# A change to a kernel

A Trainium2 kernel in Tile for eight cores. Each change is traced through the code before it is run; then its result is given, and at the end why.

## The inputs

From the reference program:

~~~python
D_MODEL = 2048
BATCH = 1
SEQ = 256
DEPTH = 1
MIX_WIDTH = D_MODEL
RWKV_HEAD_DIM = 64
RWKV_WIDTH = MIX_WIDTH // 2
RWKV_HEADS = RWKV_WIDTH // RWKV_HEAD_DIM
DECAY_LORA = 64
AAA_LORA = 64
GATE_LORA = 160
DIFF_HEAD_DIM = 64
DIFF_V_DIM = 2 * DIFF_HEAD_DIM
DIFF_WIDTH = MIX_WIDTH // 2
DIFF_HEADS = DIFF_WIDTH // DIFF_V_DIM
DIFF_QK_WIDTH = 2 * DIFF_HEADS * DIFF_HEAD_DIM
Q_BLOCK = 128
ROPE_THETA = 10000.0
D_FF = ((8 * D_MODEL // 3 + 255) // 256) * 256
N_BRANCHES = 2
NORM_EPS = 1e-6
RWKV_GN_EPS = 64e-5
SUBLN_EPS = 1e-5
RWKV_SEG_SIZES = (RWKV_WIDTH, RWKV_WIDTH, RWKV_WIDTH, DECAY_LORA, DECAY_LORA, AAA_LORA, AAA_LORA, GATE_LORA)
RWKV_COLS = sum(RWKV_SEG_SIZES)
DIFF_COLS = 2 * DIFF_QK_WIDTH + DIFF_WIDTH
GATE_COLS = N_BRANCHES * D_MODEL
IN_COLS = RWKV_COLS + DIFF_COLS + GATE_COLS
kernel_name = 'hybrid_rwkv7_diffattn_macaron_encoder'
~~~

The reference program's inputs, by name, type and shape, before any split over the cores:

~~~text
x: bfloat16 [1, 256, 2048]
ffn1_pre_g: bfloat16 [1, 2048]
ffn1_w_gu: bfloat16 [1, 2048, 11264]
ffn1_w_down: bfloat16 [1, 5632, 2048]
ffn1_post_g: bfloat16 [1, 2048]
mix_pre_g: bfloat16 [1, 2048]
w_in: bfloat16 [1, 2048, 10656]
mu_prev: bfloat16 [1, 3488]
mu_next: bfloat16 [1, 3488]
w0: bfloat16 [1, 2, 1024]
w_up: bfloat16 [1, 2, 64, 1024]
a0: bfloat16 [1, 2, 1024]
a_up: bfloat16 [1, 2, 64, 1024]
g_up: bfloat16 [1, 160, 1024]
k_k: bfloat16 [1, 1024]
k_a: bfloat16 [1, 1024]
r_k: bfloat16 [1, 16, 64]
gn_w: bfloat16 [1, 1024]
gn_b: bfloat16 [1, 1024]
lambda_q1: bfloat16 [1, 64]
lambda_k1: bfloat16 [1, 64]
lambda_q2: bfloat16 [1, 64]
lambda_k2: bfloat16 [1, 64]
subln_g: bfloat16 [1, 128]
w_branch_a: bfloat16 [1, 1024, 2048]
w_branch_b: bfloat16 [1, 1024, 2048]
w_out: bfloat16 [1, 2048, 2048]
mix_post_g: bfloat16 [1, 2048]
ffn2_pre_g: bfloat16 [1, 2048]
ffn2_w_gu: bfloat16 [1, 2048, 11264]
ffn2_w_down: bfloat16 [1, 5632, 2048]
ffn2_post_g: bfloat16 [1, 2048]
~~~

## The kernel

This version passes the check below. Parts that the changes do not touch are left out, as marked.

~~~python
import math
import numpy as np
import ml_dtypes
import concourse.bass as bass
import concourse.tile as tile
from concourse import mybir
from concourse.expressions import smin
BF = mybir.dt.bfloat16
F32 = mybir.dt.float32
A = mybir.AluOpType
AF = mybir.ActivationFunctionType
G8 = [list(range(8))]
DFF = 5632
FC = 704
RW = 3488
TH = math.exp(-0.5)
def input_shard_spec():
    c8 = ("core_a", "core_b", "hbm")
    return {
        "ffn1_w_down": (None, c8, None),
        "ffn2_w_down": (None, c8, None),
        "w_out": (None, c8, None),
# ... lines 23 to 34 left out
    }
def _bf(a):
    return np.ascontiguousarray(a.astype(ml_dtypes.bfloat16))
def _consts():
    p = np.arange(128)
    ident = np.eye(128)
    ones = np.full((128, 128), 1.0 / 2048)
    e16 = (p[:, None] % 16 == np.arange(16)[None, :]).astype(np.float64)
    early = _bf(np.concatenate([ident, ones, e16], 1))
    hblk = (p[:, None] // 64 == p[None, :] // 64).astype(np.float64)
    cen = np.eye(128) - hblk / 64
    perm = np.zeros((128, 128))
    for m in range(128):
        if m % 64 < 32:
            perm[m + 32, m] = -1
        else:
            perm[m - 32, m] = 1
    half = 32
    inv = (10000.0 ** (-np.arange(half, dtype=np.float32) / half)).astype(np.float32)
    ang = np.arange(256, dtype=np.float32)[None, :] * inv[p % 32][:, None]
    cos, sin = np.cos(ang), np.sin(ang)
    hs, s = p // 64, p % 64
    t64 = np.arange(64)
    smask = []
    for d in range(2):
        q = np.arange(128)
        ht, t = q // 64, q % 64
        same = hs[:, None] == ht[None, :]
        strict = (s[:, None] < t[None, :]) if d == 0 else (s[:, None] > t[None, :])
        incl = (s[:, None] <= t64[None, :]) if d == 0 else (s[:, None] >= t64[None, :])
        smask += [same & strict, incl, same & strict, incl]
    smask = np.concatenate([m.astype(np.float64) for m in smask], 1)
    lev = []
    for d in range(2):
        q = np.arange(128)
        ht, t = q // 64, q % 64
        same = hs[:, None] == ht[None, :]
        for l in range(6):
            b = 1 << l
            blk = (s[:, None] // (2 * b)) == (t[None, :] // (2 * b))
            so, to = (s[:, None] // b) % 2, (t[None, :] // b) % 2
            m = same & blk & ((so == 0) & (to == 1) if d == 0 else (so == 1) & (to == 0))
            lev.append(m.astype(np.float64))
    lev = np.concatenate(lev, 1)
    rst = np.ones((128, 1)) * (np.arange(260) % 65 != 0)[None, :]
    late = _bf(np.concatenate([hblk, cen, perm, cos, sin, smask, lev, rst], 1))
    return early, late
K = 1024
SPAN = {
    "early": (544, 0, 14), "rowsA": (256, 0, 0), "rowsP": (256, 0, 0), "gp": (64, 0, 0), "gv": (384, 0, 14), "onesf": (512, 0, 0),
    "xt0": (4 * K, 0, 0), "xt1": (4 * K, 0, 0), "xo": (4 * K, 0, 1), "xg": (8 * K, 0, 0), "junk": (4 * K, 0, 0),
    "R1": (K, 0, 1), "hres0": (K, 0, 14), "hres1": (K, 0, 14), "hm1": (3 * K, 0, 12), "lnr": (K, 0, 0),
    "wgu1": (44 * K, 0, 1), "wdn1": (20 * K, 0, 1),
    "wl": (2 * K, 0, 3), "wkk": (4 * K, 0, 3), "wr": (4 * K, 0, 3), "wv": (4 * K, 0, 3),
    "wq2": (4 * K, 0, 5), "wk2": (4 * K, 0, 5), "wv2": (4 * K, 0, 5), "wga": (8 * K, 0, 8), "wgb": (8 * K, 0, 8),
    "wba": (4 * K, 0, 8), "wbb": (4 * K, 0, 8), "wo": (8 * K, 0, 9),
    "rowsB": (256, 0, 3), "bv": (128, 0, 8), "wup": (512, 0, 4), "aup": (512, 0, 4),
    "gup": (K, 0, 8), "lamt": (512, 0, 3), "nlam": (32, 3, 8),
# ... lines 93 to 128 left out
    "scN": (2 * K, 5, 6),
    "mgr": (4 * K, 5, 6),
    "mg": (4 * K, 5, 7),
    "NL0": (2 * K, 5, 6),
    "sgg": (2 * K, 4, 8),
    "bs": (K, 4, 7),
    "wz": (K, 0, 14),
    "fa0": (4 * K, 13, 14), "fa1": (4 * K, 13, 14),
}
def _place(order):
    placed, off = [], {}
    for n in order:
        b, s, e = SPAN[n]
# ... lines 142 to 144 left out
        while moved:
            moved = False
            for po, pb, ps, pe in placed:
                if ps <= e and s <= pe and po < o + b and o < po + pb:
                    o = po + pb
                    moved = True
        placed.append((o, b, s, e))
        off[n] = o
    return off, max(p[0] + p[1] for p in placed)
def _pack():
    rng = np.random.default_rng(0)
    names = sorted(SPAN, key=lambda n: (-SPAN[n][0], SPAN[n][1]))
    best = _place(names)
    rank = {n: i for i, n in enumerate(names)}
    for _ in range(120):
        r2 = {n: rank[n] + rng.normal() * 8 for n in names}
        cand = _place(sorted(names, key=lambda n: r2[n]))
        if cand[1] < best[1]:
            best, rank = cand, r2
    return best
def kernel(tc, ins, outs):
    nc = tc.nc
    V, S, T, GP, SY = nc.vector, nc.scalar, nc.tensor, nc.gpsimd, nc.sync
    out = outs[0]
    early_np, late_np = _consts()
    early_d = nc.inline_tensor(early_np, name="c_early")
    late_d = nc.inline_tensor(late_np, name="c_late")
    pid = SY.partition_id()
    offs, _ = _pack()
    with tc.sbuf_pool(name="per", bufs=1) as per, tc.sbuf_pool(name="wk", bufs=2) as wk, tc.psum_pool(
        name="ps", bufs=8
    ) as pp:
        def bank(dtype=F32, ring="bk"):
            n = 512 if dtype == F32 else 1024
            return pp.tile([128, n], dtype, name=ring, tag=ring, bufs={"bk": 5, "fl": 2, "gt": 1}[ring])
        def behind(i_, dep, sync=False):
            if dep is not None:
                tc.add_manual_dep(
                    i_.ins,
                    dep.ins.name,
                    mybir.DependencyInfo(
                        mybir.DependencyClass.Sync if sync else mybir.DependencyClass.NoSync, mybir.DependencyReason.DATA
                    ),
                    reason="order",
                )
            return i_
        def tl(shape, dtype, name, at=None):
            return per.tile(shape, dtype, name=name, offset=offs[at or name])
        def wt(shape, dtype, tag, bufs=None):
            kw = {} if bufs is None else {"bufs": bufs}
            return wk.tile(shape, dtype, name=tag, tag=tag, **kw)
        S.preload_act_table_set("natural_log_exp_and_others")
        wz = per.tile([128, 512], BF, name="wz", offset=offs["wz"])
        V.memset(wz[:], 0.0)
        def warm(n, dep=None):
            pt = bank(ring="fl")
            i_ = dep
            for _ in range(n):
                i_ = behind(T.matmul(pt[:], wz[:, 0:128], wz[:], start=True, stop=True), i_)
            return i_
        warm(10)
        chain = []
        def wload(o, i, ahead=4):
            ins_ = SY.dma_start(out=o, in_=i)
            if len(chain) >= ahead:
                tc.add_manual_dep(
                    ins_.ins,
                    chain[-ahead].ins.name,
                    mybir.DependencyInfo(mybir.DependencyClass.Sync, mybir.DependencyReason.DATA),
                    reason="load pacing",
                )
            chain.append(ins_)
            return ins_
        x2 = ins["x"][0]
        xt = [tl([128, 2048], BF, f"xt{h}") for h in range(2)]
        for cc in range(2):
            for h in range(2):
                cs_ = slice(cc * 1024, (cc + 1) * 1024)
                SY.dma_start(out=xt[h][:, cs_], in_=x2[h * 128 : (h + 1) * 128, cs_])
        early = tl([128, 272], BF, "early")
        S.dma_start(out=early[:], in_=early_d[:])
        ident, ones, e16 = early[:, 0:128], early[:, 128:256], early[:, 256:272]
        rowsA = tl([96, 128], BF, "rowsA")
        rowsP = tl([16, 128], BF, "rowsP")
        S.dma_start(out=rowsP[:], in_=ins["ffn1_pre_g"][0].rearrange("(c p) -> c p", p=128))
        GP.memset(rowsA[0:16, :], 0.0)
        for i, n in enumerate(["", "ffn1_post_g", "mix_pre_g", "mix_post_g", "ffn2_pre_g", "ffn2_post_g"]):
            if i == 0:
                continue
            GP.dma_start(
                out=rowsA[i * 16 : (i + 1) * 16, :], in_=ins[n][0].rearrange("(c p) -> c p", p=128)
            )
        def load_gu(nm, tname, after=None):
            w = ins[nm][0]
            wt_ = tl([128, 16, 1408], BF, tname)
            for lo_, hi_ in ((0, 384), (384, 704)):
                up = min(hi_, 640)
                for k in range(0, 16, 4):
                    i_ = wload(
                        wt_[:, k : k + 4, lo_:hi_],
                        w[k * 128 : (k + 4) * 128, bass.ds(pid * FC + lo_, hi_ - lo_)].rearrange("(k p) c -> p k c", p=128),
                    )
                    if after is not None and k == 0:
                        hold(i_, after)
                    wload(
                        wt_[:, k : k + 4, 768 + lo_ : 768 + up],
                        w[k * 128 : (k + 4) * 128, bass.ds(pid * FC + DFF + lo_, up - lo_)].rearrange("(k p) c -> p k c", p=128),
                    )
            for k in range(0, 16, 8):
                wload(
                    wt_[:, k : k + 8, 704:768],
                    w[k * 128 : (k + 8) * 128, bass.ds(pid * FC + DFF + 640, 64)].rearrange("(k p) c -> p k c", p=128),
                )
            return wt_
        def load_gu2(afters):
            w = ins["ffn2_w_gu"][0]
            tiles = []
            for q in range(4):
                t = tl([128, 4, 1408], BF, f"wgu2{q}")
                for n_, (lo_, c0, cn) in enumerate(((0, 0, 704), (768, DFF, 640), (704, DFF + 640, 64))):
                    i_ = wload(
                        t[:, :, lo_ : lo_ + cn],
                        w[q * 512 : (q + 1) * 512, bass.ds(pid * FC + c0, cn)].rearrange("(k p) c -> p k c", p=128),
                        2,
                    )
                    if n_ == 0:
                        hold(i_, afters[q])
                tiles.append(t)
            return tiles
        wd5 = tl([128, 2048], BF, "wd5")
        GP.memset(wd5[64:128, :], 0.0)
        def load_dn(nm, tname, after=None):
            w = ins[nm][0]
            wd = tl([128, 5, 2048], BF, tname)
            for k in range(5):
                i_ = wload(wd[:, k, :], w[k * 128 : (k + 1) * 128, :])
                if after is not None and k == 0:
                    hold(i_, after)
            wload(wd5[0:64, :], w[640:704, :])
            return [wd[:, k, :] for k in range(5)] + [wd5[:]]
        def hold(i_, after):
            tc.add_manual_dep(
                i_.ins,
                after.ins.name,
                mybir.DependencyInfo(mybir.DependencyClass.Sync, mybir.DependencyReason.DATA),
                reason="load held back",
            )
        wgu1 = load_gu("ffn1_w_gu", "wgu1")
        xo = tl([32, 2048], BF, "xo")
        for h in range(2):
            wload(xo[h * 16 : (h + 1) * 16, :], x2[bass.ds(pid * 16 + h * 128, 16), :])
        wdn1 = load_dn("ffn1_w_down", "wdn1")
        win = ins["w_in"][0]
        def wcols(tag, start, n, after=None):
            w_ = tl([128, 16, n], BF, tag)
            for k in range(0, 16, 8):
                i_ = wload(
                    w_[:, k : k + 8, :],
                    win[k * 128 : (k + 8) * 128, bass.ds(start, n)].rearrange("(k p) c -> p k c", p=128),
                )
                if after is not None and k == 0:
                    hold(i_, after)
            return w_
        lstart = smin(pid * 64, pid * 32 + 128)
        wl = wcols("wl", lstart + 3072, 64)
        late = tl([128, late_np.shape[1]], BF, "late")
# ... lines 311 to 316 left out
        def lmask(d, l):
            o = 896 + 768 + (d * 6 + l) * 128
            return late[:, o : o + 128]
# ... lines 320 to 329 left out
        GP.dma_start(out=rowsB[6:8, :], in_=ins["w0"][0])
        GP.dma_start(out=rowsB[8:10, :], in_=ins["a0"][0])
        for i, n in enumerate(["k_k", "k_a"]):
            GP.dma_start(out=rowsB[10 + i : 11 + i, :], in_=ins[n][:, :])
        GP.dma_start(out=rowsB[12:13, :], in_=ins["r_k"].rearrange("o h n -> o (h n)"))
# ... lines 335 to 340 left out
        GP.dma_start(out=wup[:], in_=ins["w_up"][0].rearrange("d r c -> r d c"))
        GP.dma_start(out=aup[:], in_=ins["a_up"][0].rearrange("d r c -> r d c"))
        GP.dma_start(out=gup[0:32, 0:3, :], in_=ins["g_up"][0, 0:96, :].rearrange("(s r) c -> r s c", r=32))
        GP.dma_start(out=gup[:, 3, :], in_=ins["g_up"][0, 96:160, :])
# ... lines 345 to 347 left out
        onesf = tl([128, 128], F32, "onesf")
# ... lines 349 to 353 left out
        def gb(i, n):
            return gv[:, i * 16 : (i + 1) * 16].unsqueeze(2).to_broadcast([128, 16, n])
        xg = tl([128, 16, 256], BF, "xg")
        for b in range(4):
            pt = bank(BF)
            for j in range(4):
                c = b * 4 + j
                for h in range(2):
                    T.transpose(
                        pt[:, j * 256 + h * 128 : j * 256 + h * 128 + 128], xt[h][:, c * 128 : (c + 1) * 128], ident
                    )
            for j in range(4):
                c = b * 4 + j
                if b % 2 == 0:
                    V.tensor_scalar(xg[:, c, :], pt[:, j * 256 : (j + 1) * 256], gp[:, c : c + 1], None, A.mult)
                else:
                    S.activation(xg[:, c, :], pt[:, j * 256 : (j + 1) * 256], AF.Copy, scale=gp[:, c : c + 1])
        R1 = tl([128, 256], F32, "R1")
        pr1 = bank()
        junk = tl([128, 2048], BF, "junk")
        for h in range(2):
            ss = wt([128, 1], F32, "ss")
            S.activation(junk[:], xt[h][:], AF.Square, accum_out=ss[:])
            dg = wt([128, 128], F32, "dg")
            V.tensor_scalar(dg[:], ident, ss[:], None, A.mult)
            T.matmul(pr1[:, h * 128 : (h + 1) * 128], onesf[:], dg[:], start=True, stop=True)
        lnr = tl([128, 256], F32, "lnr")
        S.activation(lnr[:], pr1[:, 0:256], AF.Ln, bias=1e-6)
        S.activation(R1[:], lnr[:], AF.Exp, scale=-0.5)
        def glu_tile(hm, slot, n, gps, ups, R, rem=False):
            P = 64 if rem else 128
            e = wt([128, n], F32, "g_e")
            if R is not None:
                t = wt([128, n], F32, "g_t")
                V.tensor_tensor(t[0:P, :], gps, R[0:P, :], A.mult)
                src = t[0:P, :]
            else:
                src = gps
            S.activation(e[0:P, :], src, AF.Exp, scale=-1.0)
            S.activation(e[0:P, :], e[0:P, :], AF.Ln, bias=1.0)
            S.activation(e[0:P, :], e[0:P, :], AF.Exp, scale=-1.0)
            s_ = wt([128, n], F32, "g_s")
            V.tensor_tensor(s_[0:P, :], src, e[0:P, :], A.mult)
            if R is not None:
                GP.tensor_tensor(s_[0:P, :], s_[0:P, :], R[0:P, :], A.mult)
            V.tensor_tensor(hm[0:P, slot, :], ups, s_[0:P, :], A.mult)
        def evac(n, send, pb):
            if n % 2 == 0:
                S.copy(send[:, n * 512 : (n + 1) * 512], pb[:])
            else:
                V.tensor_copy(send[:, n * 512 : (n + 1) * 512], pb[:])
        def down_outer(hm, off, wd, send):
            pbs = [bank() for _ in range(4)]
            for n in range(4):
                for k in range(5):
                    T.matmul(
                        pbs[n][:], hm[:, k, off : off + 128], wd[k][:, n * 512 : (n + 1) * 512], start=(k == 0), stop=False
                    )
            for n in range(4):
                T.matmul(pbs[n][:], hm[:, 5, off : off + 128], wd[5][:, n * 512 : (n + 1) * 512], start=False, stop=True)
                evac(n, send, pbs[n])
            yield
        down_last = []
        def down(hm, off, wd, send, nk=6):
            for n in range(4):
                pb = bank()
                for k in range(nk):
                    i_ = T.matmul(
                        pb[:],
                        hm[:, k, off : off + 128],
                        wd[k][:, n * 512 : (n + 1) * 512],
                        start=(k == 0),
                        stop=(k == nk - 1),
                    )
                down_last.append(i_)
                evac(n, send, pb)
                yield
        def run(g, n=100):
            for _ in range(n):
                if next(g, "end") == "end":
                    return
        def a2a(dst, src, stream):
            with tc.collective(replica_groups=G8, shared_outs=[dst], sems=1, stream=stream) as cc:
                inc = cc.remote_dma_broadcast_einops(dst, src, remote_sem=cc.sems[0], rearrange="R (S p) f -> S (R p) f")
                cc.wait_inc(cc.sems[0], inc, acquire=[dst])
        def ag(dst, src, stream):
            with tc.collective(replica_groups=G8, shared_outs=[dst], sems=1, stream=stream) as cc:
                inc = cc.remote_dma_broadcast_einops(dst, src, remote_sem=cc.sems[0], repeat="R p f -> S p R f")
                cc.wait_inc(cc.sems[0], inc, acquire=[dst])
        def rstd_from(ps, n, lnscale, eps, add):
            l_ = wt([128, n], F32, f"ln{n}")
            S.activation(l_[:], ps, AF.Ln, bias=eps, scale=lnscale)
            r_ = wt([128, n], F32, f"rs{n}")
            S.activation(r_[:], l_[:], AF.Exp, scale=-0.5, bias=add)
            return r_
        def colsum16(sq, res):
            pb = bank()
            for c in range(16):
                i_ = T.matmul(pb[:, 0:16], ones, sq[:, c, :], start=(c == 0), stop=(c == 15))
            res.append(i_)
            return pb
        def boundary(h, recv, gpost, gpre, add, res):
            pb = bank()
            for c in range(16):
                i_ = T.matmul(pb[:, c * 16 : (c + 1) * 16], recv[:, c * 128 : (c + 1) * 128], e16, start=True, stop=True)
            res.append(i_)
            f = pb[:, 0:256].rearrange("p (c t) -> p c t", t=16)
            sq = wt([128, 16, 16], BF, "b_sq")
            S.activation(sq[:], f, AF.Square)
            t1 = wt([128, 16, 16], F32, "b_t1")
            V.tensor_tensor(t1[:], f, gb(gpost, 16), A.mult)
            yield
            pc = colsum16(sq, res)
            r_ = rstd_from(pc[:, 0:16], 16, 1.0, 1e-6, add)
            V.tensor_tensor(t1[:], t1[:], r_[:].unsqueeze(1).to_broadcast([128, 16, 16]), A.mult)
            if gpre is None:
                hj = wt([128, 2, 16, 8], BF, "hj")
                V.tensor_tensor(
                    hj[:].rearrange("p j t c -> p c j t"),
                    hres[h][:].rearrange("p (c j) t -> p c j t", j=2),
                    t1[:].rearrange("p (c j) t -> p c j t", j=2),
                    A.add,
                )
                res.append(hj)
                return
            V.tensor_tensor(hres[h][:], hres[h][:], t1[:], A.add)
            sq2 = wt([128, 16, 16], BF, "b_sq")
            S.activation(sq2[:], hres[h][:], AF.Square)
            t2 = wt([128, 16, 16], F32, "b_t2")
            V.tensor_tensor(t2[:], hres[h][:], gb(gpre, 16), A.mult)
            yield
            pc2 = colsum16(sq2, res)
            r2 = rstd_from(pc2[:, 0:16], 16, 1.0, 1e-6, 0.0)
            u = wt([128, 16, 16], BF, "b_u")
            V.tensor_tensor(u[:], t2[:], r2[:].unsqueeze(1).to_broadcast([128, 16, 16]), A.mult)
            res.append(u)
            yield
        LNH = math.log(0.5)
        uall = [None, None]
        def exchange(d0, d1, sends, gpost, gpre, add, sfx, w=0, follow=None, loads=None):
            run(d0)
            rv = [tl([128, 2048], BF, f"recv{sfx}{h}") for h in range(2)]
            a2a(rv[0][:], sends[0][:], "h0")
            res = [[], []]
            b0, b1 = (boundary(h, rv[h], gpost, gpre, add, res[h]) for h in range(2))
            def gather(h):
                ua = tl([128, 8, 256], BF, f"uall{sfx}{h}")
                ag(ua[:], res[h][3][:].rearrange("p c t -> p (c t)"), f"h{h}")
                uall[h] = ua
            if gpre is None:
                run(d1, 4)
                run(b0)
                store(0, res[0][-1])
                run(d1)
                a2a(rv[1][:], sends[1][:], "h1")
                run(b1)
                store(1, res[1][-1])
                return
            run(d1, 1)
            if loads is not None:
                loads[0](down_last[-1])
            run(d1)
            a2a(rv[1][:], sends[1][:], "h1")
            run(b0, 1)
            if loads is not None:
                loads[1](res[0][0])
            run(b0, 1)
            run(b1, 1)
            run(b0)
            gather(0)
            run(b1)
            gather(1)
            warm(w, res[0][2])
            if follow is not None:
                i_ = follow()
                if loads is not None:
                    loads[2](i_)
        def store(h, hj):
            pt = bank(BF)
            for j in range(2):
                T.transpose(pt[:, j * 128 : (j + 1) * 128], hj[:, j].rearrange("p t c -> p (t c)"), ident)
            fo = wt([128, 256], BF, "fo")
            V.tensor_copy(fo[:], pt[:, 0:256])
            fa = tl([128, 8, 256], BF, f"fa{h}")
            ag(fa[:], fo[:], f"h{h}")
            o_ = out[0, h * 128 : (h + 1) * 128, :].rearrange("(r t) (c f) -> (t c) r f", t=16, f=256)
            for k in range(2):
                (S if k and h else SY).dma_start(out=o_[k * 64 : (k + 1) * 64], in_=fa[k * 64 : (k + 1) * 64])
        def urhs(h, c):
            return uall[h][:].rearrange("p r (c t) -> p r c t", t=16)[:, :, c, :]
        hm1 = tl([128, 6, 256], BF, "hm1")
        GP.memset(hm1[64:128, 5, :], 0.0)
        pbs = [bank() for _ in range(3)]
        for c in range(16):
            for i in range(3):
                T.matmul(
                    pbs[i][:, 0:256], wgu1[:, c, i * 128 : (i + 1) * 128], xg[:, c, :], start=(c == 0), stop=(c == 15),
                    skip_group_check=True,
                )
                T.matmul(
                    pbs[i][:, 256:512], wgu1[:, c, 768 + i * 128 : 768 + (i + 1) * 128], xg[:, c, :], start=False,
                    stop=(c == 15), skip_group_check=True,
                )
        for i in range(3):
            glu_tile(hm1, i, 256, pbs[i][:, 0:256], pbs[i][:, 256:512], R1)
        for i in range(3, 5):
            pb = bank()
            for g in range(2):
                for c in range(16):
                    o = g * 768 + i * 128
                    T.matmul(
                        pb[:, g * 256 : (g + 1) * 256], wgu1[:, c, o : o + 128], xg[:, c, :], start=(c == 0), stop=(c == 15)
                    )
            glu_tile(hm1, i, 256, pb[:, 0:256], pb[:, 256:512], R1)
        pb = bank()
        for c in range(16):
            T.matmul(pb[:, 0:256], wgu1[:, c, 640:768], xg[:, c, :], start=(c == 0), stop=(c == 15))
        glu_tile(hm1, 5, 256, pb[0:64, 0:256], pb[64:128, 0:256], R1, rem=True)
        pva = bank(BF)
        T.transpose(pva[:, 0:96], rowsA[:], ident[0:96, 0:96])
        gv = tl([128, 96], F32, "gv")
        V.tensor_copy(gv[:], pva[:, 0:96])
        hres = [tl([128, 16, 16], F32, f"hres{h}") for h in range(2)]
        pxo = bank(BF)
        for c in range(16):
            T.transpose(pxo[:, c * 32 : (c + 1) * 32], xo[:, c * 128 : (c + 1) * 128], ident[0:32, 0:32])
        for h in range(2):
            V.tensor_copy(
                hres[h][:], pxo[:, 0:512].rearrange("p (c t) -> p c t", t=32)[:, :, h * 16 : (h + 1) * 16]
            )
        def half(w_, o, h, dep=None):
            for c in range(16):
                i_ = T.matmul(o[:, h * 128 : (h + 1) * 128], w_[:, c, :], urhs(h, c), start=(c == 0), stop=(c == 15))
                behind(i_, dep)
            return i_
        late_w = {}
        def load_v(dep):
            late_w["v"] = wcols("wv", pid * 128 + 2048, 128, dep)
        def load_q(dep):
            late_w["q"] = wcols("wq2", pid * 128 + RW, 128, dep)
        def load_rest(dep):
            hold(wload(late[:], late_d[:]), dep)
            late_w["k2"] = wcols("wk2", pid * 128 + RW + 1024, 128, dep)
        plo = bank()
        def proj0():
            return half(wl, plo[0:64, 0:256], 0)
        sends = [tl([128, 2048], BF, f"send{h}") for h in range(2)]
# ... lines 601 to 612 left out
        def col(i, P=128):
            return bv[0:P, i : i + 1]
# ... lines 615 to 621 left out
        V.scalar_tensor_tensor(nlam[:], le[:, 1:2], -0.2, le[:, 0:1], A.add, A.subtract)
        def proj(w_, o, dep=None):
            for h in range(2):
                half(w_, o, h, dep)
        def shift(ps, P, ci, pi, ni, name, dst):
            t = tl([P, 256], F32, name)
            S.activation(t[:], ps, AF.Copy, scale=col(ci, P))
            V.scalar_tensor_tensor(t[:, 1:256], ps[:, 0:255], col(pi, P), t[:, 1:256], A.mult, A.add)
            V.scalar_tensor_tensor(dst[:, 0:255], ps[:, 1:256], col(ni, P), t[:, 0:255], A.mult, A.add)
            GP.tensor_copy(dst[:, 255:256], t[:, 255:256])
        def flat(ap):
            return ap.rearrange("p n c -> p (n c)")
        def c4(ap):
            return ap.rearrange("p (c t) -> p c t", t=64)
        wv, wq2 = late_w["v"], late_w["q"]
        pk_, prr, pvv, pqk, pv2 = bank(), bank(), bank(), bank(ring="fl"), bank(ring="fl")
        first = ((wl, plo[0:64, 0:256]), (wkk, pk_[:, 0:256]), (wr, prr[:, 0:256]), (wv, pvv[:, 0:256]))
        for w_, o in first[1:]:
# ... lines 640 to 642 left out
        wk2 = late_w["k2"]
# ... lines 644 to 649 left out
        for w_, o in first[2:]:
# ... lines 651 to 668 left out
        def bdt(name, n):
            t = tl([128, n, 128], BF, name)
            GP.memset(t[0:64, :, 64:128], 0.0)
            GP.memset(t[64:128, :, 0:64], 0.0)
            return t
# ... lines 674 to 678 left out
        vT = tl([128, 4, 128], BF, "vT")
        def transposed(src, dst, n, dep=None):
            pt = bank(BF)
            for i in range(n):
                T.transpose(pt[:, i * 128 : (i + 1) * 128], src[:, i, :], ident)
            behind(S.copy(flat(dst[:]), pt[:, 0 : n * 128]), dep)
        def tables(name, dep):
            return behind(S.preload_act_table_set(name), dep)
        t_exp = tables("exp_and_others", kn_i)
# ... lines 688 to 690 left out
        wv2 = wcols("wv2", pid * 128 + RW + 2048, 128, lo_in)
        wga = wcols("wga", pid * 256 + RW + 3072, 256)
        wgb = wcols("wgb", pid * 256 + RW + 3072 + 2048, 256)
        wba = tl([128, 8, 256], BF, "wba")
        wbb = tl([128, 8, 256], BF, "wbb")
        wload(wbb[:], ins["w_branch_b"][0].rearrange("(k p) c -> p k c", p=128))
        wload(wba[:], ins["w_branch_a"][0].rearrange("(k p) c -> p k c", p=128))
        wo = tl([128, 2, 2048], BF, "wo")
        for k in range(2):
            wload(wo[:, k, :], ins["w_out"][0][k * 128 : (k + 1) * 128, :])
        hp = tc.high_priority()
        hp.__enter__()
# ... lines 703 to 706 left out
            T.matmul(pz[:, d * 256 : (d + 1) * 256], wup[:, d, :], thw[:, d * 256 : (d + 1) * 256], start=True, stop=True)
        for d in range(2):
            pa_i = T.matmul(pa[:, d * 256 : (d + 1) * 256], aup[:, d, :], lo[:, 2 + d, :], start=True, stop=True)
        hp.__exit__(None, None, None)
        rawq, rawk, v2 = tl([128, 256], BF, "rawq"), tl([128, 256], BF, "rawk"), tl([128, 256], BF, "v2")
        half(wq2, pqk[:, 0:256], 1)
        proj(wk2, pqk[:, 256:512], pa_i)
        S.copy(rawq[:], pqk[:, 0:256])
        S.copy(rawk[:], pqk[:, 256:512])
        proj(wv2, pv2[:, 0:256], pa_i)
        S.copy(v2[:], pv2[:, 0:256])
        hp = tc.high_priority()
        hp.__enter__()
        for d in range(2):
            behind(S.activation(sg[:, d, :], pz[:, d * 256 : (d + 1) * 256], AF.Tanh, scale=-0.5, bias=col(22 + d)), t_exp)
        for d in range(2):
            behind(S.activation(aa[:, d, :], pa[:, d * 256 : (d + 1) * 256], AF.Tanh, scale=-0.5, bias=col(24 + d)), t_exp)
        cb = tl([128, 8, 65], F32, "cb")
        sw = tl([128, 8, 65], F32, "sw")
        GP.memset(sw[:, :, 0:1], 0.0)
        for d in range(2):
            V.tensor_scalar(sw[:, d * 4 : d * 4 + 4, 1:65], c4(sg[:, d, :]), -1.0, 1.0, A.mult, A.add)
# ... lines 729 to 733 left out
        LN2 = math.log(2.0)
        S.activation(ea[:, 0:4], cx[:, 0:4], AF.Exp, scale=-TH / 2, bias=LN2)
        S.activation(eb[:, 0:4], cm[:, 0:4], AF.Exp, scale=TH / 2)
        S.activation(er[:, 0:4], cm[:, 0:4], AF.Exp, scale=-TH / 2)
# ... lines 738 to 742 left out
        def bd_mul(eng, dst, a, b):
            for hh in range(2):
                sl = slice(hh * 64, hh * 64 + 64)
                eng.tensor_tensor(dst[sl, :, hh * 64 : hh * 64 + 64], a[sl], b[sl], A.mult)
# ... lines 747 to 760 left out
        NL = [tl([128, 8, 128], BF, f"NL{l}") for l in range(0, 6)]
        Pm, Tm = tl([128, 8, 128], BF, "Pm0"), tl([128, 8, 128], BF, "Tm0")
        GS = [slice(0, 4), slice(4, 8)]
        def b4(ap):
            return ap.unsqueeze(1).to_broadcast([128, 4, 128])
# ... lines 766 to 786 left out
        RA = tl([128, 8, 128], BF, "RA")
        def mg_scores(q):
            pt = bank()
            for j in range(2):
                i, o = q * 2 + j, j * 256
                T.matmul(pt[:, o : o + 64], bez[:, i, :], rho[:, i, :], start=True, stop=True)
                T.matmul(pt[:, o + 64 : o + 192], kaz[:, i, :], alz[:, i, :], start=True, stop=True)
                T.matmul(pt[:, o + 192 : o + 256], kaz[:, i, :], rho[:, i, :], start=True, stop=True)
            S.copy(flat(raw[:, q * 2 : q * 2 + 2]), pt[:])
        def mg_mask(d):
            GP.tensor_tensor(
                mg_[:, GS[d]], raw[:, GS[d]], smask[d][:, 128:384].unsqueeze(1).to_broadcast([128, 4, 256]), A.mult
            )
        def mv(g):
            pt = bank()
            for j in range(4):
                i = g * 4 + j
                T.matmul(pt[:, j * 128 : (j + 1) * 128], mg_[:, i, 64:192], vT[:, i % 4, :], start=True, stop=True)
            S.copy(flat(RA[:, GS[g]]), pt[:])
# ... lines 806 to 875 left out
        def y_step(l, g, Tm):
            py = bank()
            for j in range(4):
                i = g * 4 + j
                T.matmul(py[:, j * 128 : (j + 1) * 128], NL[l][:, i, :], Tm[:, i, :], start=True, stop=True)
            Y = wt([128, 4, 128], BF, f"Y{g}", 1)
            S.copy(flat(Y[:]), py[:])
            return Y
# ... lines 884 to 924 left out
        pt = bank()
# ... lines 926 to 933 left out
        pt = bank()
# ... lines 935 to 969 left out
        for n_, (c, l_, r_) in enumerate(mm):
# ... lines 971 to 998 left out
        V.tensor_tensor(yt[:], pcn[:, 0:256], gg[:], A.mult)
        rg = rstd_from(psq[:, 0:256], 256, 1.0 / 64, 64e-5, 0.0)
        V.tensor_tensor(yt[:], yt[:], rg[:], A.mult)
        ya = tl([128, 256], BF, "ya")
        V.tensor_tensor(ya[:], yt[:], bon[:], A.add)
        hp.__exit__(None, None, None)
        gts = []
        for nm, w_ in (("a", wga), ("b", wgb)):
            pgt = bank(ring="gt")
            for n in range(2):
                proj(w_[:, :, n * 128 : (n + 1) * 128], pgt[:, n * 256 : (n + 1) * 256])
            e = tl([128, 512], F32, f"gt{nm}")
            S.activation(e[:], pgt[:], AF.Exp, scale=-1.0)
            S.activation(e[:], e[:], AF.Ln, bias=1.0)
            S.activation(e[:], e[:], AF.Exp, scale=-1.0)
            gts.append(e)
        yaall = tl([128, 8, 256], BF, "yaall")
        ag(yaall[:], ya[:], "h1")
        mg = []
        for w_, y_, g_ in ((wbb, yball, gts[1]), (wba, yaall, gts[0])):
            pm_ = bank()
            for n in range(2):
                for r in range(8):
                    branch_i = T.matmul(
                        pm_[:, n * 256 : (n + 1) * 256], w_[:, r, n * 128 : (n + 1) * 128], y_[:, r, :],
                        start=(r == 0), stop=(r == 7),
                    )
            V.tensor_tensor(g_[:], pm_[:], g_[:], A.mult)
            mg.append(g_)
        wdn2 = load_dn("ffn2_w_down", "wdn2", after=branch_i)
        mT = tl([128, 2, 256], BF, "mT")
        V.tensor_tensor(mT[:].rearrange("p n t -> p (n t)"), mg[0][:], mg[1][:], A.add)
        def ffn2(h, send):
            hm = hm1[:, :, h * 128 : (h + 1) * 128]
            for i in range(5):
                pb = bank(ring="fl")
                for g in range(2):
                    for c in range(16):
                        o = g * 768 + i * 128
                        T.matmul(
                            pb[:, g * 128 : (g + 1) * 128], wgu2[c // 4][:, c % 4, o : o + 128], urhs(h, c), start=(c == 0),
                            stop=(c == 15),
                        )
                glu_tile(hm, i, 128, pb[:, 0:128], pb[:, 128:256], None)
                yield
            pb = bank(ring="fl")
            for c in range(16):
                T.matmul(pb[:, 0:128], wgu2[c // 4][:, c % 4, 640:768], urhs(h, c), start=(c == 0), stop=(c == 15))
            glu_tile(hm, 5, 128, pb[0:64, 0:128], pb[64:128, 0:128], None, rem=True)
            yield from (down, down_outer)[h](hm, 0, wdn2, send)
        fsends = [tl([128, 2048], BF, f"sendf{h}") for h in range(2)]
        ff = [ffn2(h, fsends[h]) for h in range(2)]
        sends = [tl([128, 2048], BF, f"sendm{h}") for h in range(2)]
        exchange(
            *[down(mT, h * 128, [wo[:, k, :] for k in range(2)], sends[h], 2) for h in range(2)], sends, 3, 4, 0.0, "m", 7, lambda: run(ff[0], 1)
        )
        exchange(*ff, fsends, 5, None, LNH, "f")
~~~

## The check

Each version is built for the chip and then run in the instruction-level simulator with its race detector on. The run must end, and the outputs must be finite and agree with the reference within bounds. A version can fail by a data race, a semaphore race, a deadlock, NaN or inf, wrong values, a read of memory that it has not written, or a refusal by the build. The simulator fills memory that was never written with NaN and refuses most reads of bytes that still belong to an earlier tile. Tile gives a tile its slot at its first write; tiles of one tag take their slots in the order in which the code first writes them, while other ready work may be reordered; a deadlock over slots is found when the kernel is built.

## Change 1, to the kernel above

~~~diff
--- before.py
+++ after.py
@@ -78,7 +78,11 @@
     lev = np.concatenate(lev, 1)
     rst = np.ones((128, 1)) * (np.arange(260) % 65 != 0)[None, :]
     late = _bf(np.concatenate([hblk, cen, perm, cos, sin, smask, lev, rst], 1))
-    return early, late
+    m = np.arange(128)
+    pick = [(p[:, None] % 16 == m[None, :] // 8) & (m[None, :] % 8 == c) for c in range(8)]
+    same8 = (p[:, None] // 8 == m[None, :] // 8) / 2048.0
+    fin = _bf(np.concatenate([q.astype(np.float64) for q in pick] + [same8], 1))
+    return early, late, fin
 K = 1024
 SPAN = {
     "early": (544, 0, 14), "rowsA": (256, 0, 0), "rowsP": (256, 0, 0), "gp": (64, 0, 0), "gv": (384, 0, 14), "onesf": (512, 0, 0),
@@ -132,6 +136,7 @@
     "NL0": (2 * K, 5, 6),
     "sgg": (2 * K, 4, 8),
     "bs": (K, 4, 7),
+    "fin": (2304, 10, 14), "gfin": (512, 10, 14), "identf": (512, 10, 14), "blkf": (512, 10, 14), "hT0": (K, 10, 14), "hT1": (K, 10, 14),
     "wz": (K, 0, 14),
     "fa0": (4 * K, 13, 14), "fa1": (4 * K, 13, 14),
 }
@@ -166,9 +171,10 @@
     nc = tc.nc
     V, S, T, GP, SY = nc.vector, nc.scalar, nc.tensor, nc.gpsimd, nc.sync
     out = outs[0]
-    early_np, late_np = _consts()
+    early_np, late_np, fin_np = _consts()
     early_d = nc.inline_tensor(early_np, name="c_early")
     late_d = nc.inline_tensor(late_np, name="c_late")
+    fin_d = nc.inline_tensor(fin_np, name="c_fin")
     pid = SY.partition_id()
     offs, _ = _pack()
     with tc.sbuf_pool(name="per", bufs=1) as per, tc.sbuf_pool(name="wk", bufs=2) as wk, tc.psum_pool(
@@ -217,10 +223,11 @@
             return ins_
         x2 = ins["x"][0]
         xt = [tl([128, 2048], BF, f"xt{h}") for h in range(2)]
-        for cc in range(2):
+        def load_x(cc):
             for h in range(2):
                 cs_ = slice(cc * 1024, (cc + 1) * 1024)
                 SY.dma_start(out=xt[h][:, cs_], in_=x2[h * 128 : (h + 1) * 128, cs_])
+        load_x(0)
         early = tl([128, 272], BF, "early")
         S.dma_start(out=early[:], in_=early_d[:])
         ident, ones, e16 = early[:, 0:128], early[:, 128:256], early[:, 256:272]
@@ -240,6 +247,8 @@
             for lo_, hi_ in ((0, 384), (384, 704)):
                 up = min(hi_, 640)
                 for k in range(0, 16, 4):
+                    if lo_ == 0 and k == 4:
+                        load_x(1)
                     i_ = wload(
                         wt_[:, k : k + 4, lo_:hi_],
                         w[k * 128 : (k + 4) * 128, bass.ds(pid * FC + lo_, hi_ - lo_)].rearrange("(k p) c -> p k c", p=128),
@@ -273,15 +282,22 @@
             return tiles
         wd5 = tl([128, 2048], BF, "wd5")
         GP.memset(wd5[64:128, :], 0.0)
-        def load_dn(nm, tname, after=None):
+        def load_dn(nm, tname, after=None, upto=None):
             w = ins[nm][0]
             wd = tl([128, 5, 2048], BF, tname)
-            for k in range(5):
-                i_ = wload(wd[:, k, :], w[k * 128 : (k + 1) * 128, :])
-                if after is not None and k == 0:
-                    hold(i_, after)
-            wload(wd5[0:64, :], w[640:704, :])
+            def part(k0, k1, dep):
+                for k in range(k0, k1):
+                    i_ = wload(wd[:, k, :], w[k * 128 : (k + 1) * 128, :])
+                    if dep is not None and k == k0:
+                        hold(i_, dep)
+            if upto is None:
+                part(0, 5, after)
+                wload(wd5[0:64, :], w[640:704, :])
+            else:
+                part(0, upto, after)
+                rest[0] = lambda dep: (part(upto, 5, dep), wload(wd5[0:64, :], w[640:704, :]))
             return [wd[:, k, :] for k in range(5)] + [wd5[:]]
+        rest = [None]
         def hold(i_, after):
             tc.add_manual_dep(
                 i_.ins,
@@ -368,18 +384,6 @@
                     V.tensor_scalar(xg[:, c, :], pt[:, j * 256 : (j + 1) * 256], gp[:, c : c + 1], None, A.mult)
                 else:
                     S.activation(xg[:, c, :], pt[:, j * 256 : (j + 1) * 256], AF.Copy, scale=gp[:, c : c + 1])
-        R1 = tl([128, 256], F32, "R1")
-        pr1 = bank()
-        junk = tl([128, 2048], BF, "junk")
-        for h in range(2):
-            ss = wt([128, 1], F32, "ss")
-            S.activation(junk[:], xt[h][:], AF.Square, accum_out=ss[:])
-            dg = wt([128, 128], F32, "dg")
-            V.tensor_scalar(dg[:], ident, ss[:], None, A.mult)
-            T.matmul(pr1[:, h * 128 : (h + 1) * 128], onesf[:], dg[:], start=True, stop=True)
-        lnr = tl([128, 256], F32, "lnr")
-        S.activation(lnr[:], pr1[:, 0:256], AF.Ln, bias=1e-6)
-        S.activation(R1[:], lnr[:], AF.Exp, scale=-0.5)
         def glu_tile(hm, slot, n, gps, ups, R, rem=False):
             P = 64 if rem else 128
             e = wt([128, n], F32, "g_e")
@@ -402,15 +406,16 @@
                 S.copy(send[:, n * 512 : (n + 1) * 512], pb[:])
             else:
                 V.tensor_copy(send[:, n * 512 : (n + 1) * 512], pb[:])
-        def down_outer(hm, off, wd, send):
+        def down_outer(hm, off, wd, send, nk=6):
             pbs = [bank() for _ in range(4)]
             for n in range(4):
-                for k in range(5):
+                for k in range(nk - 1):
                     T.matmul(
                         pbs[n][:], hm[:, k, off : off + 128], wd[k][:, n * 512 : (n + 1) * 512], start=(k == 0), stop=False
                     )
+            k = nk - 1
             for n in range(4):
-                T.matmul(pbs[n][:], hm[:, 5, off : off + 128], wd[5][:, n * 512 : (n + 1) * 512], start=False, stop=True)
+                T.matmul(pbs[n][:], hm[:, k, off : off + 128], wd[k][:, n * 512 : (n + 1) * 512], start=False, stop=True)
                 evac(n, send, pbs[n])
             yield
         down_last = []
@@ -466,16 +471,6 @@
             pc = colsum16(sq, res)
             r_ = rstd_from(pc[:, 0:16], 16, 1.0, 1e-6, add)
             V.tensor_tensor(t1[:], t1[:], r_[:].unsqueeze(1).to_broadcast([128, 16, 16]), A.mult)
-            if gpre is None:
-                hj = wt([128, 2, 16, 8], BF, "hj")
-                V.tensor_tensor(
-                    hj[:].rearrange("p j t c -> p c j t"),
-                    hres[h][:].rearrange("p (c j) t -> p c j t", j=2),
-                    t1[:].rearrange("p (c j) t -> p c j t", j=2),
-                    A.add,
-                )
-                res.append(hj)
-                return
             V.tensor_tensor(hres[h][:], hres[h][:], t1[:], A.add)
             sq2 = wt([128, 16, 16], BF, "b_sq")
             S.activation(sq2[:], hres[h][:], AF.Square)
@@ -502,21 +497,21 @@
                 uall[h] = ua
             if gpre is None:
                 run(d1, 4)
-                run(b0)
-                store(0, res[0][-1])
+                last_residual(0, rv[0])
                 run(d1)
                 a2a(rv[1][:], sends[1][:], "h1")
-                run(b1)
-                store(1, res[1][-1])
+                last_residual(1, rv[1])
                 return
             run(d1, 1)
             if loads is not None:
-                loads[0](down_last[-1])
+                if loads[0] is not None:
+                    loads[0](down_last[-1])
             run(d1)
             a2a(rv[1][:], sends[1][:], "h1")
             run(b0, 1)
             if loads is not None:
-                loads[1](res[0][0])
+                if loads[1] is not None:
+                    loads[1](res[0][0])
             run(b0, 1)
             run(b1, 1)
             run(b0)
@@ -528,12 +523,21 @@
                 i_ = follow()
                 if loads is not None:
                     loads[2](i_)
-        def store(h, hj):
-            pt = bank(BF)
-            for j in range(2):
-                T.transpose(pt[:, j * 128 : (j + 1) * 128], hj[:, j].rearrange("p t c -> p (t c)"), ident)
+        def last_residual(h, recv):
+            pb = bank()
+            for c in range(8):
+                T.matmul(
+                    pb[:, 0:256], fin[:, c * 128 : (c + 1) * 128], recv[:, c * 256 : (c + 1) * 256], start=(c == 0), stop=(c == 7)
+                )
+            sq, ss = wt([128, 256], BF, "b_sq"), wt([128, 1], F32, "ss")
+            S.activation(sq[:], pb[:, 0:256], AF.Square, accum_out=ss[:])
+            t1 = wt([128, 256], F32, "b_t1")
+            V.tensor_tensor(t1[:], pb[:, 0:256], gfin[:], A.mult)
+            pc = bank()
+            T.matmul(pc[:, 0:1], blkf[:], ss[:], start=True, stop=True)
+            r_ = rstd_from(pc[:, 0:1], 1, 1.0, 1e-6, LNH)
             fo = wt([128, 256], BF, "fo")
-            V.tensor_copy(fo[:], pt[:, 0:256])
+            V.scalar_tensor_tensor(fo[:], t1[:], r_[:], hT[h][:], A.mult, A.add)
             fa = tl([128, 8, 256], BF, f"fa{h}")
             ag(fa[:], fo[:], f"h{h}")
             o_ = out[0, h * 128 : (h + 1) * 128, :].rearrange("(r t) (c f) -> (t c) r f", t=16, f=256)
@@ -554,6 +558,19 @@
                     pbs[i][:, 256:512], wgu1[:, c, 768 + i * 128 : 768 + (i + 1) * 128], xg[:, c, :], start=False,
                     stop=(c == 15), skip_group_check=True,
                 )
+            if c == 11:
+                R1 = tl([128, 256], F32, "R1")
+                pr1 = bank()
+                junk = tl([128, 2048], BF, "junk")
+                for h in range(2):
+                    ss = wt([128, 1], F32, "ss")
+                    S.activation(junk[:], xt[h][:], AF.Square, accum_out=ss[:])
+                    dg = wt([128, 128], F32, "dg")
+                    V.tensor_scalar(dg[:], ident, ss[:], None, A.mult)
+                    T.matmul(pr1[:, h * 128 : (h + 1) * 128], onesf[:], dg[:], start=True, stop=True)
+                lnr = tl([128, 256], F32, "lnr")
+                S.activation(lnr[:], pr1[:, 0:256], AF.Ln, bias=1e-6)
+                S.activation(R1[:], lnr[:], AF.Exp, scale=-0.5)
         for i in range(3):
             glu_tile(hm1, i, 256, pbs[i][:, 0:256], pbs[i][:, 256:512], R1)
         for i in range(3, 5):
@@ -710,10 +727,10 @@
         hp.__exit__(None, None, None)
         rawq, rawk, v2 = tl([128, 256], BF, "rawq"), tl([128, 256], BF, "rawk"), tl([128, 256], BF, "v2")
         half(wq2, pqk[:, 0:256], 1)
-        proj(wk2, pqk[:, 256:512], pa_i)
+        proj(wk2, pqk[:, 256:512])
         S.copy(rawq[:], pqk[:, 0:256])
         S.copy(rawk[:], pqk[:, 256:512])
-        proj(wv2, pv2[:, 0:256], pa_i)
+        proj(wv2, pv2[:, 0:256])
         S.copy(v2[:], pv2[:, 0:256])
         hp = tc.high_priority()
         hp.__enter__()
@@ -1014,20 +1031,20 @@
             gts.append(e)
         yaall = tl([128, 8, 256], BF, "yaall")
         ag(yaall[:], ya[:], "h1")
-        mg = []
+        mT = tl([128, 2, 256], BF, "mT")
         for w_, y_, g_ in ((wbb, yball, gts[1]), (wba, yaall, gts[0])):
-            pm_ = bank()
             for n in range(2):
+                pm_ = bank()
                 for r in range(8):
                     branch_i = T.matmul(
-                        pm_[:, n * 256 : (n + 1) * 256], w_[:, r, n * 128 : (n + 1) * 128], y_[:, r, :],
-                        start=(r == 0), stop=(r == 7),
+                        pm_[:, 0:256], w_[:, r, n * 128 : (n + 1) * 128], y_[:, r, :], start=(r == 0), stop=(r == 7)
                     )
-            V.tensor_tensor(g_[:], pm_[:], g_[:], A.mult)
-            mg.append(g_)
-        wdn2 = load_dn("ffn2_w_down", "wdn2", after=branch_i)
-        mT = tl([128, 2, 256], BF, "mT")
-        V.tensor_tensor(mT[:].rearrange("p n t -> p (n t)"), mg[0][:], mg[1][:], A.add)
+                gn_ = g_[:, n * 256 : (n + 1) * 256]
+                V.tensor_tensor(gn_, pm_[:, 0:256], gn_, A.mult)
+                if w_ is wba:
+                    V.tensor_tensor(mT[:, n, :], gts[1][:, n * 256 : (n + 1) * 256], gn_, A.add)
+            if w_ is wbb:
+                wdn2 = load_dn("ffn2_w_down", "wdn2", branch_i, 2)
         def ffn2(h, send):
             hm = hm1[:, :, h * 128 : (h + 1) * 128]
             for i in range(5):
@@ -1035,11 +1052,12 @@
                 for g in range(2):
                     for c in range(16):
                         o = g * 768 + i * 128
-                        T.matmul(
+                        i_ = T.matmul(
                             pb[:, g * 128 : (g + 1) * 128], wgu2[c // 4][:, c % 4, o : o + 128], urhs(h, c), start=(c == 0),
                             stop=(c == 15),
                         )
                 glu_tile(hm, i, 128, pb[:, 0:128], pb[:, 128:256], None)
+                gu_last.append(i_)
                 yield
             pb = bank(ring="fl")
             for c in range(16):
@@ -1047,9 +1065,37 @@
             glu_tile(hm, 5, 128, pb[0:64, 0:128], pb[64:128, 0:128], None, rem=True)
             yield from (down, down_outer)[h](hm, 0, wdn2, send)
         fsends = [tl([128, 2048], BF, f"sendf{h}") for h in range(2)]
+        gu_last = []
+        fin = tl([128, 1152], BF, "fin")
+        gfin = tl([128, 256], BF, "gfin")
+        identf, blkf = tl([128, 128], F32, "identf"), tl([128, 128], F32, "blkf")
+        def load_fin(dep):
+            rest[0](dep)
+            wload(fin[:], fin_d[:])
+            wload(
+                gfin[:].rearrange("(t c) f -> t c f", c=8),
+                ins["ffn2_post_g"][0].rearrange("(c f) -> c f", f=256).unsqueeze(0).to_broadcast([16, 8, 256]),
+            )
+            GP.tensor_copy(identf[:], ident)
+            GP.tensor_copy(blkf[:], fin[:, 1024:1152])
+            for h in range(2):
+                hj = wt([128, 2, 16, 8], F32, "hj")
+                GP.tensor_copy(
+                    hj[:].rearrange("p j t c -> p c j t"), hres[h][:].rearrange("p (c j) t -> p c j t", j=2)
+                )
+                pt = bank()
+                for j in range(2):
+                    T.matmul(
+                        pt[:, j * 128 : (j + 1) * 128], hj[:, j].rearrange("p t c -> p (t c)"), identf[:], start=True, stop=True
+                    )
+                V.tensor_copy(hT[h][:], pt[:, 0:256])
+        hT = [tl([128, 256], F32, f"hT{h}") for h in range(2)]
+        def ff0():
+            run(ff[0], 1)
+            return gu_last[-1]
         ff = [ffn2(h, fsends[h]) for h in range(2)]
         sends = [tl([128, 2048], BF, f"sendm{h}") for h in range(2)]
         exchange(
-            *[down(mT, h * 128, [wo[:, k, :] for k in range(2)], sends[h], 2) for h in range(2)], sends, 3, 4, 0.0, "m", 7, lambda: run(ff[0], 1)
+            *[(down_outer, down)[h](mT, h * 128, [wo[:, k, :] for k in range(2)], sends[h], 2) for h in range(2)], sends, 3, 4, 0.0, "m", 7, ff0, (None, None, load_fin)
         )
         exchange(*ff, fsends, 5, None, LNH, "f")
~~~

### Trace

1. The diff, hunk by hunk.
- `_consts` gains `fin`: eight 128-column `pick` matrices and `same8`, 1152 bf16 columns.
- `SPAN` gains `fin`, `gfin`, `identf`, `blkf`, `hT0` and `hT1`, all for phases 10 to 14.
- The second half of `xt` loads inside `load_gu`, at `lo_ == 0 and k == 4`.
- `load_dn` can stop at `upto` and leave the remainder in `rest[0]`.
- The `R1` block moves into the first matmul loop, at `c == 11`.
- `down_outer` takes `nk`.
- `boundary` loses its `gpre is None` end, and `last_residual` replaces it together with the transposes of `store`.
- `exchange` accepts None in `loads`.
- `proj(wk2…)` and `proj(wv2…)` lose `pa_i`.
- The branch product uses four banks, not two, and `mT` is written in halves.
- `load_fin` and `ff0` are new. Half 0 of exchange "m" uses `down_outer`.

2. Sizes. `fin` is 1152 × 2 = 2304 bytes and `gfin` 256 × 2 = 512. `identf` and `blkf` are 128 × 4 = 512 each, and each `hT` is 256 × 4 = 1024. Every `SPAN` entry agrees. Tag `hj` grows from 512 to 1024 bytes per buffer; `ln1` and `rs1` are tiny. `_place` is partly left out and the total cannot be formed; growth is small.

3. Does `xt` get both halves before its reads? `load_gu` is called once, for ffn1, and reaches `k == 4` with `lo_ == 0` exactly once. That call stands before the transposes in the code, so Tile sees write before read. Columns 1024 to 2047 are written by `load_x(1)`. Closed.

4. Is `R1` written before its use? At `c == 11` three `pbs` banks are open and `pr1` is the fourth of five `bk` slots. Its matmuls with `start=True` clear bits only in their own bank, as the Trainium skill's PSUM page says, so the open `pbs` groups keep theirs. `pr1` columns 0:128 and 128:256 are complete single-matmul groups. `R1` is finished in code before `glu_tile(hm1, 0, …)`. No fault.

5. Do the freed `proj` calls disturb an open group? `half(wq2, pqk[:, 0:256], 1)` and `proj(wk2, pqk[:, 256:512])` share a bank. If a `wk2` group began inside the `wq2` group, its `start=True` would clear that group's bits. Tile tracks dependencies by bank and keeps two TensorE writes of one tile in queue order. The first loop needs this as well: `start=False` at columns 256:512 must follow the gate's `start=True`. `pa_i` touched another bank and did not separate these groups. `pv2` has its own `fl` bank. Could `wv2` wait on work behind it? Its load is held by `lo_in`, whose line is left out; `lo_in` cannot depend on `proj(wv2)`, written later. Closed.

6. Branch product. The first trip has `wbb`, n = 0: `pm_[:, 0:256]` and `gts[1][:, 0:256]`; then n = 1 with 256:512. The `wba` trips write `mT[:, 0, :]` and `mT[:, 1, :]`, reading `gts[1]` halves already multiplied. All 512 columns of `mT` are written. `load_dn(..., branch_i, 2)` runs after `wbb`, writing k = 0 and 1 of `wdn2`. Should its bytes overlap an older tile, the first write waits for that tile's release. The span of `wdn2` is left out.

7. Slots for `down_outer(mT, 0, …, 2)`. Four `pm_` tiles come first, then four `pbs`. The fourth `pm_` is first written before `pbs[0]`, and every `pm_` frees after its VectorE multiply. Four `pbs` fit in five slots. With nk = 2 the first loop runs k = 0 with `start=True`, and the second k = 1 with `stop=True`. No cycle. `down_last` gets nothing from `down_outer`, but `loads[0]` is None there.

8. `load_fin`. `rest[0]` was set in the branch loop, before `exchange` calls it. `ff0` returns `gu_last[-1]`, appended before the first yield of `ffn2`. The remaining loads write k = 2, 3 and 4 and `wd5[0:64]`, with `wd5[64:128]` still zero from its memset. `down` for ff[0] reads them later in code. GpSimd's `blkf` copy waits for `fin`; that load waits on paced loads and on one gate matmul needing only `uall[0]`. No return edge shows. GpSimd touches only SBUF here.

9. `hT`. `hj` copies `hres`, already updated by exchange "m", as (j, t, c). The fp32 matmul with `identf` gives row t·8 + c, column j·128 + p, feature c·256 + j·128 + p. `pt` is one bank with disjoint columns, and each group is a single matmul. VectorE evacuates it. `hT` is bound before `load_fin` runs.

10. `last_residual`. For row m = 37, t = 4 and c = 5: only `pick[5]` selects it, from partitions p with p % 16 = 4, summing eight ranks, with columns 1280:1536. The group starts at c = 0 and stops at c = 7 over the same columns. `ss` holds one row's square sum. `blkf` adds the eight rows 32 to 39 over 2048, and 1/2048 is exact in bf16. `rstd_from` with `LNH` gives half the reciprocal root, as before. `fo` = `t1`·`r_` + `hT`, in the (t c) layout that `o_` reads. ScalarE and VectorE both read `pb`; Tile serialises a same-bank pair of engines. Operands are legal.

11. Does `gfin` receive every row? Its destination is `gfin[:].rearrange("(t c) f -> t c f", c=8)`: t steps 8 partitions, c steps 1, f runs 256. The source steps 0, 256 and 1, giving row t·8 + c feature c·256 + f, the values wanted. The DMA page of the Trainium skill warns that a non-leading SBUF dimension stepping whole partitions builds and runs but mis-addresses on the chip. Taken that way, c = 1 would land 512 bytes further inside partition 8t, and rows such as 1 would stay unwritten. The flat reading of the pattern fills all 128 rows exactly. The printed lines do not show whether the lowering or the simulator follows the flat reading, so this is a real hazard on silicon but not a certain failure of this check.

12. Slots in the last exchange. `bk` order: the two `load_fin` tiles, ff[0]'s four `down` banks, `pb` and `pc` of half 0, four `pbs`, then `pb` and `pc` of half 1. Code order matches the dependencies: `pb` needs only `recvf0`, which every core's half 0 sends without needing ff[1]'s down product. The unused `boundary` generators never run. Tags `b_sq` and `b_t1` keep their byte sizes.

13. Forecast. Arithmetic, bank order and slot order close. The riskiest access is the `gfin` load; as a flat pattern, `"(t c) f -> t c f"` covers rows 0 to 127 once. Should it be mis-addressed, unwritten rows would be read in `t1`. A pass is the likelier result, with considerable doubt there.

Verdict before the run: it passes the check (chance of passing: 62 in 100).

### Result

The version read memory that it had not written, or went out of bounds.

~~~text
concourse.bass_interp.WorkerFailure: Worker process crashed during simulation: 1 (exit code 1), 2 (exit code 1), 3 (exit code 1), 4 (exit code 1), 5 (exit code 1), 6 (exit code 1), 7 (exit code 1), 8 (exit code 1)
Worker 1 raised ValueError: gfin_1952: access pattern [[2048, 16], [1, 2048]] at element offset 0, with 2-byte elements, spans bytes [0, 4096) of each partition, counted from the tensor's first byte there, but the tensor's bytes there are [0, 512). On trn2 a run past the end does not wrap into the next partition: it lands on whatever is allocated after the tensor in the same one. Keep the access inside the tensor, or allocate one tensor that covers the whole range
(The other workers' errors are in this exception's `raised`, and on stderr.)
~~~

## Trying a fix

Step 11 names this access. `"(t c) f -> t c f"` makes c a partition step behind dim 0, so [2048, 16], [1, 2048] asks 4096 bytes of partition 8t, where `gfin` has 512. The repair must carry partitions in dim 0 alone: one load per t.

~~~diff
--- before.py
+++ after.py
@@ -1073,8 +1073,6 @@
             rest[0](dep)
             wload(fin[:], fin_d[:])
-            wload(
-                gfin[:].rearrange("(t c) f -> t c f", c=8),
-                ins["ffn2_post_g"][0].rearrange("(c f) -> c f", f=256).unsqueeze(0).to_broadcast([16, 8, 256]),
-            )
+            for t in range(16):
+                wload(gfin[t * 8 : (t + 1) * 8, :], ins["ffn2_post_g"][0].rearrange("(c f) -> c f", f=256))
             GP.tensor_copy(identf[:], ident)
             GP.tensor_copy(blkf[:], fin[:, 1024:1152])
~~~

Sixteen loads of eight rows cover rows 0 to 127 once, and row t·8 + c receives features c·256 to c·256 + 255 inside its 512 bytes. No tile or byte is added. The loads join the pacing chain, each waiting only on an earlier load, so no cycle forms. The remaining doubt is a second fault in `last_residual` or in the `hT` matmuls, which the crash may have hidden. A pass is the likelier result. Chance of passing: 80 in 100.

The patched version passed the check.

The run confirms that sixteen loads of eight rows, each with its partitions in dim 0, cure the fault; the patched version was not run on a chip. The rest of the change stays; one load becomes sixteen in the pacing chain. "each waiting only on an earlier load" is too narrow: a write of `gfin` also waits for the last use of any tile written earlier on its bytes. No other printed view of an SBUF tensor that `dma_start` or `wload` receives splits the partitions; the `rearrange=` strings of the collectives are a separate form.

## Why change 1 failed

An SBUF operand of a DMA takes its partitions from dim 0 alone; every later step runs on inside the same partition. The message states this for trn2, and the Trainium skill's DMA page gives the same rule. Before the change, the gains came in through `rowsA[i * 16 : (i + 1) * 16, :]`, sixteen rows on dim 0, and a transpose on TensorE spread them, so no load had to step partitions twice.

The fault is not the simulator's alone: the DMA page reports such accesses as measured on trn2, writing into whatever lies after the tensor in the same partition. That this kernel does so is not run on a chip.

The trace in hindsight. Step 11 went wrong. It quoted the faulty view, cited the rule, and worked out that c = 1 would land 512 bytes further along the partition; then it left the matter to whether "the lowering or the simulator follows the flat reading". Step 13 leaned on that flat reading for its forecast, though it kept a doubt: "as a flat pattern, `"(t c) f -> t c f"` covers rows 0 to 127 once".

The print was enough to see the fault. By the measured rule, rows such as 1 of `gfin` stay unwritten and are then read in `t1`. The stated check counts a read of memory not written as a failure, so that rule should have decided the forecast. Step 13's fallback, unwritten rows read in `t1`, was also not what came first: the access pattern itself was refused.

Step 8 calls the instruction that holds the loads "one gate matmul"; `gu_last[-1]` is the last matmul of g = 1, the up half, which also reads `uall[0]` and not `uall[1]`, so its conclusion stands. Step 9 says each `hT` group "is a single matmul"; per column half that is right. Step 12 says that `pb` "needs only `recvf0`"; its matmuls also read `fin`, whose load does not depend on ff[1]'s down product, so the slot order stands. The 512 bytes of `gfin` in step 2 are right, but were not set against the length of the run that the view asks for.

To carry over. When a change adds a DMA whose SBUF side is a rearranged view, check that only the leading dimension steps partitions (the DMA page exempts a destination walked through a DGE shape register), and compare the bytes of the later dimensions' run with the tensor's bytes per partition.
